# A change to a kernel

A Trainium2 kernel in raw Bass. Each change is traced through the code before it is run; then its result is given, and at the end why.

## The inputs

From the reference program:

~~~python
D_MODEL = 1024
BATCH = 1
SEQ = 256
DEPTH = 1
GRID_W = 64
CTX_LEN = 256
NORM_EPS = 1e-6
ROPE_BASE = 10000.0
MASK_VALUE = -1e30
DA_HEADS = 4
DA_HEAD_DIM = 64
Q_BLOCK = 128
WA_HEADS = 8
WA_KV_HEADS = 2
WA_GROUP = WA_HEADS // WA_KV_HEADS
WA_HEAD_DIM = 64
WINDOW = 128
BAND_BLOCK = WINDOW
QA_COLS = DA_HEADS * 2 * DA_HEAD_DIM
KA_COLS = DA_HEADS * 2 * DA_HEAD_DIM
VA_COLS = DA_HEADS * 2 * DA_HEAD_DIM
QB_COLS = WA_HEADS * WA_HEAD_DIM
KB_COLS = WA_KV_HEADS * WA_HEAD_DIM
VB_COLS = WA_KV_HEADS * WA_HEAD_DIM
IN_COLS = QA_COLS + KA_COLS + VA_COLS + QB_COLS + KB_COLS + VB_COLS
SPLIT_POINTS = [QA_COLS, QA_COLS + KA_COLS, QA_COLS + KA_COLS + VA_COLS,
                QA_COLS + KA_COLS + VA_COLS + QB_COLS,
                QA_COLS + KA_COLS + VA_COLS + QB_COLS + KB_COLS]
DA_OUT = DA_HEADS * 2 * DA_HEAD_DIM
WA_OUT = WA_HEADS * WA_HEAD_DIM
MIX_WIDTH = DA_OUT + WA_OUT
N_EXPERTS = 32
TOP_K = 4
D_EXPERT = 1024
SWIGLU_LIMIT = 7.0
MOBA_HEADS = 8
def setup_inputs(seed=0):
    out = dict(first_inputs(seed))
    for name, value in second_inputs(seed + 1).items():
        if name != "x":
            out[name + "_2"] = value
    return out
def setup_inputs(seed=0):
    import zlib
    import numpy as np
    out = dict(_drawn_inputs(seed))
    spreads = {}
    factors = {'norm1_g': 2.961,
     'lam_k1': 8.0,
     'lam_q2': 8.0,
     'sink': 64.0,
     'b_router': 3.815,
     'b_gate_up': 8.0,
     'b_down': 22.104,
     'norm_mem_2': 3.091,
     'ffn_conv_b_2': 3.446,
     'subln_g': 3.0,
     'swa_sinks_2': 4.478}
    for name, (base, spread) in spreads.items():
        noise = np.random.default_rng([zlib.crc32(name.encode()), seed]).standard_normal(out[name].shape)
        drawn = base * np.exp(spread * noise) if base else spread * noise
        out[name] = __import__('jax').numpy.asarray(drawn.astype(out[name].dtype))
    for name, factor in factors.items():
        out[name] = (out[name] * factor).astype(out[name].dtype)
    return out
~~~

## The kernel

This version passes the check below. Parts that the changes do not touch are left out, as marked.

~~~python
from contextlib import ExitStack
import numpy as np
import concourse.bass as bass
from concourse import mybir
F32 = mybir.dt.float32
F32R = mybir.dt.float32r
I32 = mybir.dt.int32
U32 = mybir.dt.uint32
ALU = mybir.AluOpType
ACT = mybir.ActivationFunctionType
AX = mybir.AxisListType
P = 128
D = 1024
# ... lines 14 to 52 left out
AT_X = 0
# ... lines 54 to 69 left out
AT_GMB, AT_GSW, AT_GME = 8192, 22272, 4096
AT_MERGED = 10240
AT_FT, AT_UB, AT_GELU, AT_FHI = 4096, 9728, 11776, 13312
# ... lines 73 to 100 left out
def build(nc, io, out):
    ctx = ExitStack()
    with ctx:
        def sb(name, shape, dt=F32):
            return ctx.enter_context(nc.sbuf_tensor(name, shape, dt))
        def sem(name):
            return ctx.enter_context(nc.semaphore(name))
# ... lines 108 to 195 left out
        xg, sgt, s_hot = buf(AT_XG, KC, 2 * SLOTS), buf(AT_SGT, T), buf(AT_S, TT, 2, SLOTS)
        sg_hot, esel = buf(AT_SG, TT, 2 * SLOTS), buf(AT_SEL, SLOTS)
        memT, bias = buf(AT_MEM, KC, T), buf(AT_BIAS, 8, 384)
        b_gu, b_dn = buf(AT_BGU, 2 * D_EXPERT), buf(AT_BDN, D)
        g_e, lin_e, sig_e, u_e, a_e = (buf(x, 512) for x in (AT_G, AT_LIN, AT_SIGM, AT_U, AT_A))
        aT_e, y_e = buf(AT_AT, 4, P), buf(AT_Y, 512)
        sq_m = buf(AT_PT + 1536, 2, T)
        w_scaled, w_shift = buf(AT_KME, KC, N_EXPERTS), buf(AT_KME + 256, KC, N_EXPERTS)
        x_tm, diag = buf(AT_X, TT, D), buf(AT_DIAG, TT, P)
        g2_diag, g2_rows = buf(AT_G2D, KC, P), buf(AT_G2, 512)
        final_row, post_row, last_row = buf(AT_GROW, D), buf(AT_POSTROW, D), buf(AT_LASTROW, D)
        unread_tm = {"mix": buf(AT_S2, D), "post": buf(AT_QMB, D), "last": buf(AT_H, D)}
        step_tm = {"post": buf(AT_GME, TT, D), "last": buf(AT_UB, TT, D)}
        h, k_me, v_me = buf(AT_H, KC, T), buf(AT_KME, 4, T), buf(AT_VME, TT, 512)
        q_mb, k_mb, v_mb = buf(AT_QMB, 4, T), buf(AT_KMB, 4, T), buf(AT_VMB, TT, 512)
        q_sw, k_sw, v_sw = buf(AT_QSW, 4, T), buf(AT_KSW, 2, T), buf(AT_VSW, TT, P)
        q_me = buf(AT_QME, 4, T)
        s_c, e_c = buf(AT_S2, 2, 2, T), buf(AT_E2, 2, 2, T)
        pT_c = [buf(AT_PT2 + 512 * b, 2, 2, P) for b in range(2)]
        oT = [q_mb, q_sw, q_me]
        gate = [buf(AT_GMB, KC, T), buf(AT_GSW, KC, T), buf(AT_GME, KC, T)]
        merged = buf(AT_MERGED, KC, T)
        fT = buf(AT_FT, FC, T)
        x_hi, h_lo = buf(AT_HI, KC, T, of=arena_r), buf(AT_H, KC, T, of=arena_r)
        merged_lo = buf(AT_MERGED, KC, T, of=arena_r)
        f_hi, f_lo = buf(AT_FHI, FC, T, of=arena_r), buf(AT_FT, FC, T, of=arena_r)
        u_gate = [buf(AT_UB + 1024 * b, 2, T) for b in range(2)]
        u_val = [buf(AT_UB + 1024 * b + 512, 2, T) for b in range(2)]
        gelu = buf(AT_GELU, 2, T)
        small_in, x_in, ctx_in, bucket_in = sem("small_in"), sem("x_in"), sem("ctx_in"), sem("bucket_in")
        slot_full = [sem(f"slot_full{i}") for i in range(RING)]
        ada_mm, moe_units = sem("ada_mm"), sem("moe_units")
        mem_in, bgu_in, bdn_in = sem("mem_in"), sem("bgu_in"), sem("bdn_in")
        bias_out, bias_in, sw_bias_in = sem("bias_out"), sem("bias_in"), sem("sw_bias_in")
        dve_chain = sem("dve_chain")
        ones_set, cs_zero, csig_set, cs_set, bgu_zero = (sem("ones_set"), sem("cs_zero"), sem("csig_set"),
                                                         sem("cs_set"), sem("bgu_zero"))
        brow_mm, brow_set = sem("brow_mm"), sem("brow_set")
        sq_set, sq_used = sem("sq_set"), sem("sq_used")
        ms_set, root_set = sem("ms_set"), sem("root_set")
        lam_set, lame_set, subln_set = sem("lam_set"), sem("lame_set"), sem("subln_set")
        ada_row, ada_t, ada_col = sem("ada_row"), sem("ada_t"), sem("ada_col")
        hx_x, hx_c, scaled1 = sem("hx_x"), sem("hx_c"), sem("scaled1")
        proj_mm, proj_dve, proj_act = sem("proj_mm"), sem("proj_dve"), sem("proj_act")
        sc_mm, max_set, exp_set, p_set = sem("sc_mm"), sem("max_set"), sem("exp_set"), sem("p_set")
        sinkexp_set = sem("sinkexp_set")
        pt_mm, pt_set, pv_mm, pv_set = sem("pt_mm"), sem("pt_set"), sem("pv_mm"), sem("pv_set")
        ov_set, osq_set, oms_set, oroot_set, yda_set = (sem("ov_set"), sem("osq_set"), sem("oms_set"),
                                                        sem("oroot_set"), sem("yda_set"))
        out_mm, x1_set = sem("out_mm"), sem("x1_set")
        router_set, consts_mm = sem("router_set"), sem("consts_mm")
        log_mm, log_set, top_set, tope_set, route_set = (sem("log_mm"), sem("log_set"), sem("top_set"),
                                                         sem("tope_set"), sem("route_set"))
        tm_set = sem("tm_set")
        rank_mm, most_set = sem("rank_mm"), sem("most_set")
        gt_mm, gt_set, bdn_set = sem("gt_mm"), sem("gt_set"), sem("bdn_set")
        g2_set, g2_mm, rows_in, x2_mm, z_set = (sem("g2_set"), sem("g2_mm"), sem("rows_in"), sem("x2_mm"),
                                                sem("z_set"))
        sum_set, diag_set, turn_mm, mo_mm = sem("sum_set"), sem("diag_set"), sem("turn_mm"), sem("mo_mm")
        w_hi_set, w_lo_set, part_mm, c_act = sem("w_hi_set"), sem("w_lo_set"), sem("part_mm"), sem("c_act")
        h_hi_set, h_lo_set = sem("h_hi_set"), sem("h_lo_set")
        mg_hi_set, mg_lo_set, f_hi_set, f_lo_set = (sem("mg_hi_set"), sem("mg_lo_set"), sem("f_hi_set"),
                                                    sem("f_lo_set"))
        kv_mm, kv_act, x1_mm, bias_mm = sem("kv_mm"), sem("kv_act"), sem("x1_mm"), sem("bias_mm")
        kvw_in = {"k": sem("keys_in"), "v": sem("values_in")}
# ... lines 261 to 267 stand in the diff
        quarter_in = {(q, i): sem(f"quarter_in{q}{i}") for q in (1, 2) for i in range(3)}
        gather_mm, x_ready, s_ready, sel_ready = sem("gather_mm"), sem("x_ready"), sem("s_ready"), sem("sel_ready")
        sg_ready, h_free, g_ready, sig_ready = sem("sg_ready"), sem("h_free"), sem("g_ready"), sem("sig_ready")
        u_ready, a_ready, at_mm, at_ready = sem("u_ready"), sem("a_ready"), sem("at_mm"), sem("at_ready")
        sgt_mm, sgt_ready, y_ready = sem("sgt_mm"), sem("sgt_ready"), sem("y_ready")
        more_done, shifted = sem("more_done"), sem("shifted")
        more_full = {at: sem(f"more_full{at}") for at in PAIRS}
        def units(stream, plan):
            at, out_ = 0, []
            for _, _, _, n_ in plan:
                out_.append(io[stream][at:at + P * n_].rearrange("(p n) -> p n", p=P))
                at += P * n_
            return out_
        w_gu, w_dn = io["w_gate_up"], io["w_down"]
        first, second, memory = units("first", FIRST), units("second", SECOND), units("memory", MEMORY)
        def unit_dst(index, src):
            return ring[:, index, 0:src.shape[1]]
        WIDE_FROM = U_MOD2 + 2
        WIDE = RING - RING1
        SLOT_1 = [u % RING1 if u < WIDE_FROM else RING1 + u - WIDE_FROM if u < WIDE_FROM + WIDE else (u - WIDE) % RING1
                  for u in range(U_MOE)]
        def filled(u):
            return 16 * SLOT_1[:u + 1].count(SLOT_1[u])
        def fills1(at):
            return SLOT_1.count(at)
        def last_in(at):
            return max(u for u in range(U_MOE) if SLOT_1[u] == at)
        def filled_c(c):
            at = SLOT_C[c % RING2]
            return 16 * (fills1(at) + (N_EXPERTS if at in PAIRS else 0) + c // RING2 + 1)
        JOBS = ([("qa", 0), ("qa", 1)] + [("ka", i) for i in range(4)] + [("va", i) for i in range(4)]
                + [("qb", 0), ("qb", 1), ("kb", 0), ("vb", 0), ("vt", 0)])
        ROPED = [i for i, (n, _) in enumerate(JOBS) if n[0] in "qk"]
        COPIED = [i for i, (n, _) in enumerate(JOBS) if n[0] in "kv"]
        EARLY = 10
        MEM_JOB = 4
        BIAS_JOB = 2
        COL_BANKS = (6, 4, 3, 2)
        ROW_BANKS = (5, 7)
        PARTS1 = [(U_IN + u, 512, m) for u in range(4) for m in range(4)] + [(U_IN + 4, 2 * P, m) for m in range(2)]
        N_PARTS1 = len(PARTS1)
        JOB_PARTS = ([(0, 1), (2, 3)] + [(4 + i,) for i in range(4)] + [(8 + i // 2 * 2, 9 + i // 2 * 2) for i in range(4)]
                     + [(12, 13), (14, 15), (16,), (17,), ()])
        LAST_JOB = [max(n for n, parts in enumerate(JOB_PARTS) if p in parts) for p in range(N_PARTS1)]
        def part1(p, of):
            u, width, m = PARTS1[p]
            return of[:, SLOT_1[u], 0:KC * width].rearrange("p (k n) -> p k n", k=KC)[:, :, P * m:P * m + P]
        def split_after(n):
            free = [p for p in range(HI_PARTS, N_PARTS1) if LAST_JOB[p - HI_PARTS] == n]
            return free
        def upto(jobs, n):
            return sum(j <= n for j in jobs)
        N_DA, N_AT = 8, 16
        def step_a(a):
            return (a // 4, a % 4) if a < N_DA else ((a - N_DA) % 2, (a - N_DA) // 2)
        def p_upto(a):
            return a + 1 if a < N_DA else N_DA + 2 * (a - N_DA + 1)
        TURNS = []
        for a in range(N_AT + 2):
            if 1 <= a <= N_AT:
                TURNS.append(("p", a - 1, 0))
                if a - 1 >= N_DA:
                    TURNS.append(("p", a - 1, 1))
        TURNS += [("y", 0, 0), ("y", 1, 0)]
        def turn(kind, a, c=0):
# ... lines 333 to 381 left out
        def chain(engine, done):
            count = [0]
            def link(ins):
                count[0] += 1
                ins.then_inc(done, 1)
                engine.wait_ge(done, count[0])
# ... lines 388 to 396 left out
        def _(sp):
            def load(u, dst, src):
# ... lines 399 to 403 left out
                sp.dma_start(dst, src).then_inc(slot_full[at], 16)
# ... lines 405 to 425 left out
                pair_of(0, w_gu[N_EXPERTS - 1, 1], slot_full)
                for q, e in ((1, N_EXPERTS - 2), (2, N_EXPERTS - 1)):
                    sp.wait_ge(moe_units, (N_EXPERTS - 1) * UNITS_EXPERT - 2 + q)
                    whole = ring[:, PAIRS[q]:PAIRS[q] + 2, :].rearrange("p a n -> p (a n)")
                    for i in range(4):
                        at = slice(SLOT // 2 * i, SLOT // 2 * i + SLOT // 2)
                        sp.dma_start(whole[:, at], w_dn[e][:, at]).then_inc(
                            quarter_in[q, i] if i < 3 else slot_full[PAIRS[q]], 16)
            sp.dma_start(xT, io["xT"]).then_inc(x_in, 16)
            sp.dma_start(hx[:, :, T:2 * T], io["ctxT"]).then_inc(ctx_in, 16)
            for u, src in enumerate(first):
                if u == U_IN + 4:
                    sp.dma_start(memT, io["memT"]).then_inc(mem_in, 16)
                load(u, unit_dst(SLOT_1[u], src), src)
                if u == U_OUT:
                    for at in (PAIRS[0], PAIRS[0] + 1):
                        sp.wait_ge(*freed[last_in(at)])
                    pair_of(0, w_gu[0, 0], slot_full)
            for q, src in ((1, w_gu[0, 1]), (2, w_gu[1, 0])):
                for at in (PAIRS[q], PAIRS[q] + 1):
                    sp.wait_ge(*freed[last_in(at)])
                pair_of(q, src, slot_full)
            sp.wait_ge(x1_mm, TT)
            for i in range(3):
                load_memory(i)
            sp.wait_ge(most_set, 1)
            count = sp.value_load(most_i[0:1, 0:1], min_val=0, max_val=T)
            sp.wait_ge(bias_mm, 1)
            sp.dma_start(final_row, io["rows"][:, 0, :]).then_inc(rows_in, 16)
            stream()
            with sp.If(count > SLOTS):
                with sp.Fori(1, ROUNDS_MORE + 1) as r:
                    with sp.Fori(0, N_EXPERTS) as e:
                        for q, src in ((0, w_gu[e, 0]), (1, w_gu[e, 1]), (2, w_dn[e])):
                            sp.wait_ge(moe_units, (r * N_EXPERTS + e) * UNITS_EXPERT + (q - 2))
                            pair_of(q, src, more_full)
                sp.wait_ge(moe_units, (ROUNDS_MORE + 1) * N_EXPERTS * UNITS_EXPERT)
            for c, src in enumerate(second):
                at = SLOT_C[c % RING2]
                if c < RING2:
                    sp.wait_ge(moe_units, UNITS_EXPERT * (N_EXPERTS - 1) + 1 + PAIRS.index(at // 2 * 2))
                else:
                    sp.wait_ge(*freed_c[c - RING2])
                sp.dma_start(unit_dst(at, src), src).then_inc(slot_full[at], 16)
            for t in range(TT):
                for half in range(2):
                    sp.wait_ge(o_set, 2 * t + half + 1)
                    at = slice(512 * half, 512 * half + 512)
                    sp.dma_start(out[:, t, at], x_tm[:, t, at]).then_inc(o_out, 16)
            sp.wait_ge(o_out, 16 * 2 * TT)
        def bias_loads(engine, group, landed):
            for qt in range(TT):
                keys, at = P * (qt + 1), P * qt
                for quad in range(4):
                    q_last = P * qt + 32 * quad + 31
                    src = bass.AP(bias_rows, 512 * 8 * group + T - 1 - q_last, [[1, 32], [512, 8], [1, keys]])
                    engine.dma_start(bias[32 * quad:32 * quad + 32, :, at:at + keys], src).then_inc(landed, 16)
        BIAS_LOADS = 4 * TT
        @block.gpsimd
        def _(pool):
            nc.gpsimd.memset(eps[:, 0:1], EPS).then_inc(ones_set, 1)
            nc.gpsimd.memset(eps[:, 1:2], 4 * EPS).then_inc(ones_set, 1)
            nc.gpsimd.memset(ones[:], 1.0).then_inc(ones_set, 1)
            nc.gpsimd.memset(cs, 0.0).then_inc(cs_zero, 1)
            pool.wait_ge(pv_mm, N_AT)
# ... lines 491 to 496 stand in the diff
                return nc.tensor.matmul(out_, lhsT, rhs, start=start, stop=stop, **kw)
            def sum_squares(norm, src, bank, width, k0=0, k1=KC):
                for k in range(k0, k1):
                    pe.wait_ge(sq_set, KC * norm + k + 1)
                    mm(ps[:, bank, 0:width], ones[:], src[:, k % 2, :], k == 0, k == KC - 1).then_inc(sq_used, 1)
            def keep_warm(bank, count):
                for _ in range(count):
                    mm(ps[:, bank, 0:T], ident, cos, True, True)
            pe.wait_ge(ones_set, 3)
            sum_squares(NORM1, sq, 7, 2 * T)
            def ada_rows(n, bank):
                u = n if n < 4 else U_MOD2 + n - 4
                w = slot(SLOT_1[u], KC)
                pe.wait_ge(slot_full[SLOT_1[u]], filled(u))
                if n:
                    pe.wait_ge(ada_row, n)
                for k in range(KC):
                    for j in range(4):
                        last = mm(ps[32 * j:32 * j + 32, bank, 0:P], cs[:, k, :], w[:, k, P * j:P * j + P],
                                  k == 0, k == KC - 1)
                last.then_inc(ada_mm, 1)
            def ada_turn(n, bank):
                pe.wait_ge(ada_row, n + 1)
                if n > 4:
                    pe.wait_ge(ada_col, n)
                nc.tensor.transpose(ps[:, bank, 0:P], modrow[:, n % 2, :], ident).then_inc(ada_t, 1)
            pe.wait_ge(cs_set, 1)
            for n in range(4):
                ada_rows(n, 5)
                ada_turn(n, COL_BANKS[n])
            keep_warm(0, 6)
            def split_product(o, hi, lo, x_hi_, x_lo_, first, last):
                mm(o, hi, x_hi_, first, False, skip_group_check=True)
                mm(o, hi, x_lo_, False, False, skip_group_check=True)
                return mm(o, lo, x_hi_, False, last, skip_group_check=True)
            def project(n):
                name, i = JOBS[n]
                if n >= 2:
                    pe.wait_ge(proj_dve, upto(ROPED, n - 2))
                    if upto(COPIED, n - 2):
                        pe.wait_ge(proj_act, upto(COPIED, n - 2))
                bank = ps[:, n % 2, :]
                if name == "vt":
                    pe.wait_ge(proj_act, upto(COPIED, n - 1))
                    for t in range(4):
                        last = nc.tensor.transpose(bank[:, P * t:P * t + P], vb_t[:, P * t:P * t + P], ident)
                    last.then_inc(proj_mm, 1)
                    return
                if name == "va":
                    p = JOB_PARTS[n][0]
                    pe.wait_ge(w_lo_set, p + 2)
                    u, _, m = PARTS1[p]
                    w_hi = w_high[:, p % HI_PARTS:p % HI_PARTS + 2].rearrange("p c k n -> p k c n")
                    w_lo = ring_r[:, SLOT_1[u], :].rearrange("p (k n) -> p k n", k=KC)[:, :, P * m:P * m + 2 * P]
                    for c in range(2):
                        t = 2 * (i % 2) + c
                        tok = slice(P * t, P * t + P)
                        for k in range(KC):
                            last = split_product(bank[:, T * c:T * c + T], hx_hi[:, k, tok], hx_lo[:, k, tok], w_hi[:, k],
                                                 w_lo[:, k], k == 0, k == KC - 1)
                else:
                    wide = T if name[0] == "q" else 2 * T
                    for c, p in enumerate(JOB_PARTS[n]):
                        w_hi, w_lo = part_hi(p), part1(p, ring_r)
                        pe.wait_ge(w_lo_set, p + 1)
# ... lines 562 to 882 left out
            for k in range(KC):
                if k >= 4:
                    pe.wait_ge(h_lo_set, 2 * KC + k - 3)
                for t in range(TT):
                    last = turned(x_tm, t, k)
# ... lines 888 to 1026 left out
            for t in range(TT):
                pe.wait_ge(diag_set, TT + t + 1)
                for k in range(KC):
                    if t and k >= 4:
                        pe.wait_ge(h_lo_set, 3 * KC + k - 3)
                    last = turned(x_tm, t, k)
# ... lines 1033 to 1056 left out
        def _(act):
# ... lines 1058 to 1065 left out
            def square(norm, k, dst, src, scale=1.0):
                if k >= 2:
                    act.wait_ge(sq_used, KC * norm + k - 1)
                A(dst, src, ACT.Square, scale=scale).then_inc(sq_set, 1)
# ... lines 1070 to 1159 left out
            def copy_memory(n):
                act.wait_ge(kv_mm, n + 1)
                kind, i, part_ = chunk(n)
                dst = k_me[:, n] if kind == "k" else v_me[:, part_, T * (i - 2):T * (i - 2) + T]
                A(dst, ps[:, 2, 0:T], ACT.Copy).then_inc(kv_act, 1)
# ... lines 1165 to 1290 left out
            def copy_c(n):
# ... lines 1292 to 1298 left out
                if name == "kvsw":
# ... lines 1300 to 1302 left out
                    dst, src = v_sw, ps[:, bank_c(n), T:2 * T].rearrange("p (a b) -> p a b", a=2)
                elif name == "vmb":
                    dst, src = v_mb[:, :, T * i:T * i + T], pair
                else:
                    to = {"qmb": q_mb, "kmb": k_mb, "qsw": q_sw, "qme": q_me}[name]
                    dst, src = to[:, 2 * i:2 * i + 2], pair
                A(dst, src, ACT.Copy).then_inc(c_act, 1)
            def square_tm(stage, n, src, total, scale=1.0):
                if n:
                    act.wait_ge(sum_set, n)
                A(unread_tm[stage].rearrange("p (a b) -> p a b", a=2), src, ACT.Square, scale=scale,
# ... lines 1314 to 1325 left out
                square_tm("mix", t, banks_tm(4 + 2 * t), sums_mix[:, 1, t:t + 1])
            for t in range(TT):
                act.wait_ge(z_set, t + 1)
                square_tm("mix", TT + t, halves(x_tm[:, t]), sums_mix[:, 0, t:t + 1])
            act.wait_ge(ms_set, 1)
            A(roots_mix[:], roots_mix[:], ACT.Sqrt).then_inc(root_set, 1)
            load_table(ACT.Exp)
            split_hi_part(HI_PARTS - 1)
            for k in range(KC):
                turned_hi(k, col("mix_pre"), 0)
            for n in range(C_EARLY):
                copy_c(n)
                if n + 2 <= C_EARLY:
                    split_hi(n + 2)
            def copy_turn_c(s):
                kind, j, qt, keys, heads = step_c(s)
                nk = keys // P
                act.wait_ge(c_pt, s + 1)
                if s >= 2:
                    act.wait_ge(c_pv, s - 1)
                A(pT_c[s % 2][:, 0:heads, 0:nk, :], ps[:, 2, 0:P * heads * nk].rearrange("p (a b c) -> p a b c", a=heads, b=nk),
                  ACT.Copy).then_inc(c_pts, 1)
            for a in range(N_C + 2):
                if a < N_C:
                    kind, j, qt, keys, heads = step_c(a)
                    b = a % 2
                    act.wait_ge(c_max, a + 1)
                    if a >= 2:
                        act.wait_ge(c_pt, a - 1)
                    for c in range(heads):
                        src = s_c[:, b, c, 0:keys] if kind < 2 else ps[:, 4 + 2 * b, 0:keys]
                        A(e_c[:, b, c, 0:keys], src, ACT.Exp, bias=negm[:, b, c:c + 1],
                          scale=MEM_SCALE if kind == 2 else 1.0, accum_out=esum[:, b, c:c + 1]).then_inc(c_exp, 1)
                    if kind == 1:
                        for c in range(heads):
                            A(esink[:, b, c:c + 1], col("swa_sink")[:, 2 * j + c:2 * j + c + 1], ACT.Exp,
                              bias=negm[:, b, c:c + 1]).then_inc(c_sink, 1)
                if c_filler(a) is not None:
                    split_hi(c_filler(a) + 1)
                    copy_c(c_filler(a))
                if 1 <= a <= N_C:
                    copy_turn_c(a - 1)
                if a >= 2:
                    kind, j, qt, keys, heads = step_c(a - 2)
                    act.wait_ge(c_pv, a - 1)
                    A(oT[kind][:, j, P * qt:P * qt + P], ps[:, 3, 0:P], ACT.Copy).then_inc(c_pvs, 1)
            load_table(ACT.Sqrt)
            act.dma_start(post_row, io["rows"][:, 1, :]).then_inc(rows_in, 16)
            act.dma_start(last_row, io["rows"][:, 2, :]).then_inc(rows_in, 16)
            split_hi(J_OUT + 1)
            for i in range(4):
                act.wait_ge(mg_set, 4 + i + 1)
                A(x_hi[:, 2 * i:2 * i + 2], merged[:, 2 * i:2 * i + 2], ACT.Copy).then_inc(mg_hi_set, 1)
            def root_tm(done, sums, roots, t, twice=0):
                act.wait_ge(sum_set, done)
                A(roots[:, t:t + 1], sums[:, t:t + 1], ACT.Sqrt, bias=eps[:, twice:twice + 1],
                  scale=(4.0 if twice else 1.0) / D).then_inc(root_set, 1)
            for n in range(2, 5):
                split_hi(J_OUT + n)
            for t in range(TT):
                if t:
                    act.wait_ge(part_mm, 2 * J_OUT + KC)
                else:
                    act.wait_ge(mo_mm, 1)
                square_tm("post", 2 * TT + t, banks_tm(4 + 2 * t), sums_post[:, t:t + 1], scale=0.5)
# ... lines 1391 to 1397 stand in the diff
            split_hi_part(2 * J_UP + 3)
            for k in range(KC):
                turned_hi(k, col("ffn_pre"), KC)
            def hidden_hi(n):
                act.wait_ge(f_set, n + 1)
                A(f_hi[:, 2 * n:2 * n + 2], fT[:, 2 * n:2 * n + 2], ACT.Copy).then_inc(f_hi_set, 1)
            for n in range(FC // 2):
                if n >= 2:
                    act.wait_ge(f_set, n - 1)
                for two in range(2):
                    act.wait_ge(part_mm, done(J_UP + 2 * n + two))
                    for c in range(2):
                        ch = FC * two + 2 * n + c
                        A((u_gate, u_val)[two][n % 2][:, c], ps[:, UP_BANK + 2 * (n % 2) + two, T * c:T * c + T], ACT.Identity,
                          bias=col("conv_b")[:, ch:ch + 1],
                          scale=col("conv_w")[:, 88 + ch:89 + ch]).then_inc(tap2_set, 1)
                    split_hi(J_UP + 2 * n + two + 2)
                act.wait_ge(conv_set, 2 * n + 1)
                if n >= 1:
                    act.wait_ge(f_set, n)
                A(gelu, u_gate[n % 2], ACT.Gelu_apprx_tanh).then_inc(gelu_set, 1)
                if n >= 1:
                    hidden_hi(n - 1)
            hidden_hi(FC // 2 - 1)
            for j in range(J_DN + 2, N_JOBS):
                split_hi(j)
            load_table(ACT.Sqrt)
            for t in range(TT):
                act.wait_ge(y_mm, t + 1)
                square_tm("last", 4 * TT + t, banks_tm(2 * t), sums_last[:, t:t + 1])
                root_tm(4 * TT + t + 1, sums_last, roots_last, t)
        @block.vector
        def _(dve):
            V = nc.vector
            link = chain(dve, dve_chain)
            dve.wait_ge(small_in, 16)
            lam4 = col("lam").rearrange("p (a b d) -> p a b d", a=2, b=2)
            link(V.tensor_tensor(lamw[:], lam4[:, :, 0], lam4[:, :, 1], ALU.mult))
            V.tensor_reduce(lamv[:, 0:2], lamw[:], AX.X, ALU.add).then_inc(lam_set, 1)
            dve.wait_ge(csig_set, 1)
            dve.wait_ge(cs_zero, 1)
            cvec = col("cvec").rearrange("p (k v) -> p k v", v=2)
            V.tensor_tensor(cs[:, :, 0:2], cvec, csig[:].rearrange("p (k v) -> p k v", v=2),
                            ALU.mult).then_inc(cs_set, 1)
            V.tensor_scalar(subln_s[:], col("subln"), 1.0 - LAM_INIT, None, ALU.mult).then_inc(subln_set, 1)
            neg_lam = lamv[:, 1:2]
            dve.wait_ge(root_set, 1)
            link(V.reciprocal(r1, rope1))
            for k in range(KC):
                V.tensor_tensor(hx[:, k, 0:T], xT[:, k], r1[:, 0:T], ALU.mult)
                last = V.tensor_tensor(hx[:, k, T:2 * T], hx[:, k, T:2 * T], r1[:, T:2 * T], ALU.mult)
            link(last)
            rinv = nrm[:, 0]
            def inverse_rms(norm):
                dve.wait_ge(root_set, norm + 1)
                link(V.reciprocal(rinv, nrm[:, 1]))
            def times(dst, src, g):
                return V.scalar_tensor_tensor(dst, src, g, rinv, ALU.mult, ALU.mult)
            def ada_columns(n, bank):
                dve.wait_ge(ada_t, n + 1)
                src = ps[:, bank, 0:P].rearrange("p (j v) -> p j v", j=4)[:, :, 0:2]
                b_mod = col("b_mod")[:, 4 * n:4 * n + 4].unsqueeze(2).to_broadcast([P, 4, 2])
                V.tensor_tensor(modcol[:, 4 * n:4 * n + 4, :], src, b_mod, ALU.add).then_inc(ada_col, 1)
            for n in range(4):
                ada_columns(n, COL_BANKS[n])
            dve.wait_ge(ada_col, 4)
            V.scalar_tensor_tensor(scale1[:], modcol[:, 8:16, :], 1.0,
                                   col("norm1_g").unsqueeze(2).to_broadcast([P, KC, 2]), ALU.add,
# ... lines 1466 to 1476 left out
            def modulated(k, half):
                at = slice(T * half, T * half + T)
                V.tensor_scalar(hx[:, k, at], hx[:, k, at], scale1[:, k, half:half + 1], modcol[:, k, half:half + 1],
                                ALU.mult, ALU.add).then_inc((hx_x, hx_c)[half], 1)
# ... lines 1481 to 1495 left out
            def rope(n):
                if n in ROPED:
# ... lines 1498 to 1510 left out
                    if name == "kb":
                        for kv in range(2):
                            rows_ = slice(HD * kv, HD * kv + HD)
                            for half in range(2):
                                last = V.tensor_tensor(kb[HD * half:HD * half + HD, kv, 0:T], rope1[rows_, 0:T],
                                                       shuf[rows_, 0:T], ALU.add)
                    else:
                        dst = (qa if name == "qa" else qb)[:, 2 * i:2 * i + 2] if nt == 2 else ka[:, i:i + 1, 0:T]
                        last = V.tensor_tensor(dst, wide(rope1[:, 0:w]), wide(shuf[:, 0:w]), ALU.add)
# ... lines 1520 to 1528 left out
            def maxima(a):
# ... lines 1530 to 1533 left out
                if a >= N_DA:
                    far = banks[:, :, P:2 * P] if qt == 0 else banks[:, :, 0:P]
                    link(V.tensor_tensor(far, far, col("wmask")[:, P * qt:P * qt + P].unsqueeze(1).to_broadcast([P, 2, P]),
                                         ALU.add))
# ... lines 1538 to 1544 left out
            def normalise(s):
                b = s % 2
                dve.wait_ge(exp_set, 2 * (s + 1))
                if s < N_DA:
# ... lines 1549 to 1551 left out
                    V.scalar_tensor_tensor(e_a[:, b, 0], e_a[:, b, 0], rsum[:, b, 0:1], e_a[:, b, 1], ALU.mult,
                                           ALU.add).then_inc(p_set, 1)
                else:
                    dve.wait_ge(sinkexp_set, 2 * (s - N_DA + 1))
                    link(V.tensor_tensor(tot[:], esum[:, b], esink[:, b], ALU.add))
# ... lines 1557 to 1560 left out
            for a in range(N_AT + 1):
# ... lines 1562 to 1565 left out
                if a == 0:
                    dve.wait_ge(lame_set, 1)
                    link(V.tensor_tensor(lamv[:, 0:1], lamv[:, 3:4], lamv[:, 2:3], ALU.subtract))
                    link(V.tensor_scalar(lamv[:, 1:2], lamv[:, 0:1], -LAM_INIT, None, ALU.add))
# ... lines 1570 to 1574 left out
                if a in (6, 10):
# ... lines 1576 to 1578 left out
                    link(V.tensor_reduce(part_, heads(o_sq), AX.X, ALU.add))
                    V.tensor_scalar(part_, part_, 1.0 / P, EPS, ALU.mult, ALU.add).then_inc(oms_set, 1)
# ... lines 1581 to 1591 left out
            link(V.scalar_tensor_tensor(scale2[:], modcol[:, 32:40, 0], 1.0, col("norm2_g"), ALU.add, ALU.mult))
# ... lines 1593 to 1595 left out
            for n in (4, 2, 1):
                last = V.tensor_tensor(w_shift[:, 0:n], w_shift[:, 0:n], w_shift[:, n:2 * n], ALU.add)
# ... lines 1598 to 1601 left out
            for m in range(KC):
                dve.wait_ge(out_mm, m // 2 + 1)
                V.scalar_tensor_tensor(xT[:, m], ps[:, m // 2 % 2, T * (m % 2):T * (m % 2) + T], modcol[:, 16 + m, 0:1],
                                       xT[:, m], ALU.mult, ALU.add).then_inc(x1_set, 1)
                if m == 1:
                    dve.wait_ge(sq_set, KC * NORM2 + 2)
                    V.tensor_tensor(squares, x1_sq[:, 0], x1_sq[:, 1], ALU.add).then_inc(sq_used, 1)
                elif m % 2:
                    for k in (m - 1, m):
                        dve.wait_ge(sq_used, KC * NORM2 + k - 1)
                        dve.wait_ge(sq_set, KC * NORM2 + k + 1)
                        V.tensor_tensor(squares, squares, x1_sq[:, k], ALU.add).then_inc(sq_used, 1)
                if m == 1:
# ... lines 1615 to 1619 left out
                    V.tensor_tensor(router_c[:], ps[:, 2, 0:N_EXPERTS], col("b_router"), ALU.add)
# ... lines 1621 to 1626 left out
            for t in range(TT):
                last = V.scalar_tensor_tensor(logits[:, t], ps[:, 3, 32 * t:32 * t + 32], roots_2[:, t:t + 1], router_c[:],
                                              ALU.mult, ALU.add)
# ... lines 1630 to 1644 left out
            for t in range(TT):
                last = V.tensor_reduce(chosen[:, t], pick[:, t].rearrange("p k e -> p e k"), AX.X, ALU.add)
# ... lines 1647 to 1655 left out
            for t in range(TT):
                last = V.tensor_reduce(gates[:, t, 0:N_EXPERTS], pick[:, t].rearrange("p k e -> p e k"), AX.X, ALU.add)
# ... lines 1658 to 1660 left out
            link(V.scalar_tensor_tensor(rank[:, :, 0:N_EXPERTS], ps[:, 3, 128:192].rearrange("p (a b) -> p a b", a=TT), 1.0,
                                        chosen[:], ALU.add, ALU.mult))
            link(V.tensor_scalar(rank[:, :, 0:N_EXPERTS], rank[:, :, 0:N_EXPERTS], -1.0, None, ALU.add))
# ... lines 1664 to 1679 left out
            def hidden_act(n, freed, after=None):
# ... lines 1681 to 1688 left out
                V.scalar_tensor_tensor(u_e, lin_e, 1.0, g_e, ALU.add, ALU.mult).then_inc(u_ready, 1)
# ... lines 1690 to 1692 left out
            def more_dve(r):
                V.tensor_scalar(rank[:], rank[:], -float(SLOTS), None, ALU.add).then_inc(shifted, 1)
# ... lines 1695 to 1759 left out
            for t in range(TT):
                dve.wait_ge(sum_set, t + 1)
                V.tensor_tensor(halves(x_tm[:, t]), banks_tm(4 + 2 * t), halves(final_row), ALU.mult).then_inc(z_set, 1)
            dve.wait_ge(sum_set, 2 * TT)
            V.tensor_scalar(roots_mix[:, 1], sums_mix[:, 1], 1.0 / D, EPS, ALU.mult, ALU.add)
            link(V.tensor_scalar(eps_mix[:], sums_mix[:, 1], EPS / D, EPS * EPS, ALU.mult, ALU.add))
            V.scalar_tensor_tensor(roots_mix[:, 0], sums_mix[:, 0], 1.0 / D, eps_mix[:], ALU.mult,
                                   ALU.add).then_inc(ms_set, 1)
# ... lines 1768 to 1779 left out
            for t in range(TT):
                V.tensor_scalar(x_tm[:, t], x_tm[:, t], roots_mix[:, 1, t:t + 1], None, ALU.mult)
# ... lines 1782 to 1784 left out
            def maxima_c(a):
# ... lines 1786 to 1791 left out
                    link(V.stream_shuffle(flat, flat, reverse32))
                dve.wait_ge(c_sc, a + 1)
                src = banks
                if kind < 2:
                    src = s_c[:, b, :, 0:keys]
                    link(V.scalar_tensor_tensor(src, banks, QK_SCALE, bias[:, 2 * j:2 * j + 2, P * qt:P * qt + keys],
                                                ALU.mult, ALU.add))
                link(V.tensor_reduce(mx[:, b, 0:heads], src, AX.X, ALU.max))
                if kind == 1:
                    link(V.tensor_tensor(mx[:, b], mx[:, b], col("swa_sink")[:, 2 * j:2 * j + 2], ALU.max))
                V.tensor_scalar(negm[:, b, 0:heads], mx[:, b, 0:heads], -MEM_SCALE if kind == 2 else -1.0, None,
                                ALU.mult).then_inc(c_max, 1)
            def normalise_c(s):
                kind, j, qt, keys, heads = step_c(s)
                b = s % 2
                dve.wait_ge(c_exp, sum(step_c(x)[4] for x in range(s + 1)))
                total = esum[:, b, 0:heads]
                if kind == 1:
                    dve.wait_ge(c_sink, 2 * (s - 15))
                    link(V.tensor_tensor(tot[:], esum[:, b], esink[:, b], ALU.add))
                    total = tot[:]
                link(V.reciprocal(rsum[:, b, 0:heads], total))
                for c in range(heads):
                    last = V.tensor_scalar(e_c[:, b, c, 0:keys], e_c[:, b, c, 0:keys], rsum[:, b, c:c + 1], None, ALU.mult)
                last.then_inc(c_p, 1)
            part = [buf(AT_E2 + 512 * b, 2, T) for b in range(2)]
            def merge(n):
                b, i = n // 4, n % 4
                chunks = slice(2 * i, 2 * i + 2)
                dve.wait_ge(br_mm, n + 1)
                src = ps[:, n % 2, :].rearrange("p (a b) -> p a b", a=2)
                dst = gate[0][:, chunks] if b == 0 else part[n % 2]
                V.scalar_tensor_tensor(dst, gate[b][:, chunks], 1.0, src, ALU.add, ALU.mult).then_inc(br_used, 1)
                if b:
                    dve.wait_ge(br_used, n + 1)
                    if b == 2:
                        dve.wait_ge(mg_set, n - 7)
                    V.tensor_tensor(merged[:, chunks], (gate[0] if b == 1 else merged)[:, chunks], part[n % 2],
                                    ALU.add).then_inc(mg_set, 1)
            def merged_low(i):
                dve.wait_ge(mg_hi_set, i + 1)
                V.tensor_tensor(merged_lo[:, 2 * i:2 * i + 2], merged[:, 2 * i:2 * i + 2],
                                x_hi[:, 2 * i:2 * i + 2].bitcast(F32), ALU.subtract).then_inc(mg_lo_set, 1)
            for a in range(N_C + 1):
                if a < N_C:
                    maxima_c(a)
                if a >= 1:
                    normalise_c(a - 1)
                if c_filler(a) is not None:
                    split_lo(c_filler(a) + 1)
                if a >= BR_STEP:
                    merge(a - BR_STEP)
            for n in range(N_C + 1 - BR_STEP, 12):
                merge(n)
                if n == 5:
                    split_lo(J_OUT + 1)
                if n >= 9:
                    merged_low(n - 9)
            merged_low(3)
            for n in range(3):
                split_lo(J_OUT + n + 2)
            def step_of(stage, t, bank, roots, row, done, at=slice(0, D)):
                part_ = step_tm[stage][:, t, at]
                if at.stop - at.start == D:
# ... lines 1856 to 1862 stand in the diff
                dve.wait_ge(root_set, NORM_MIX + 2 + t)
                link(V.reciprocal(roots_post[:, t:t + 1], roots_post[:, t:t + 1]))
                step_of("post", t, 4 + 2 * t, roots_post, post_row, x3_set)
            split_lo_part(2 * J_UP + 2)
            for t in range(TT):
                dve.wait_ge(root_set, NORM_MIX + 2 + TT + t)
                link(V.reciprocal(roots_ffn[:, t:t + 1], roots_ffn[:, t:t + 1]))
                V.tensor_scalar(diag[:, t], ident, roots_ffn[:, t:t + 1], None, ALU.mult).then_inc(diag_set, 1)
            for k in range(KC):
                turned_lo(k, col("ffn_pre"), 3 * KC)
            split_lo_part(2 * J_UP + 3)
            def product(n):
                dve.wait_ge(gelu_set, n + 1)
                dve.wait_ge(conv_set, 2 * n + 2)
                V.tensor_tensor(fT[:, 2 * n:2 * n + 2], gelu, u_val[n % 2], ALU.mult).then_inc(f_set, 1)
            def hidden_lo(n):
                dve.wait_ge(f_hi_set, n + 1)
                V.tensor_tensor(f_lo[:, 2 * n:2 * n + 2], fT[:, 2 * n:2 * n + 2],
                                f_hi[:, 2 * n:2 * n + 2].bitcast(F32), ALU.subtract).then_inc(f_lo_set, 1)
            for n in range(FC // 2):
                for two in range(2):
                    u = (u_gate, u_val)[two][n % 2]
                    for tap, late in ((1, 1), (0, 2)):
                        for c in range(2):
                            ch = FC * two + 2 * n + c
                            src = ps[:, UP_BANK + 2 * (n % 2) + two, T * c:T * c + T]
                            if tap:
                                dve.wait_ge(tap2_set, 4 * n + 2 * two + 2)
                            last = V.scalar_tensor_tensor(u[:, c, late:T], src[:, 0:T - late],
                                                          col("conv_w")[:, 44 * tap + ch:44 * tap + ch + 1], u[:, c, late:T],
                                                          ALU.mult, ALU.add)
                        if tap:
                            link(last)
                        else:
                            last.then_inc(conv_set, 1)
                    split_lo(J_UP + 2 * n + two + 2)
                if n >= 1:
                    product(n - 1)
                if n >= 2:
                    hidden_lo(n - 2)
            product(FC // 2 - 1)
            hidden_lo(FC // 2 - 2)
            hidden_lo(FC // 2 - 1)
            for j in range(J_DN + 2, N_JOBS):
                split_lo(j)
            for t in range(TT):
                dve.wait_ge(root_set, NORM_MIX + 2 + 2 * TT + t)
                link(V.reciprocal(roots_last[:, t:t + 1], roots_last[:, t:t + 1]))
                for half in range(2):
                    step_of("last", t, 2 * t, roots_last, last_row, o_set, slice(512 * half, 512 * half + 512))
def chunks_first(v):
    return np.asarray(v).reshape(-1, P).T
def features_first(x):
    return np.ascontiguousarray(np.asarray(x)[0].T.reshape(KC, P, T).transpose(1, 0, 2))
def everywhere(v):
    return np.broadcast_to(np.asarray(v).reshape(1, -1), (P, np.asarray(v).size))
def shape_constants():
    f = np.float32
    p = np.arange(P)
    tok = np.arange(T)
    nf = HD // 4
    inv = (f(10000.0) ** (-np.arange(nf, dtype=f) / f(nf))).astype(f)
    row = (p % HD) < HD // 2
    pos = np.where(row[:, None], (tok // GRID_W)[None], (tok % GRID_W)[None]).astype(f)
    angle = (pos * inv[p % nf][:, None]).astype(f)
# ... lines 1928 to 1956 left out
    for name, src in (("b_mod", "b_mod"), ("norm1_g", "norm1_g"), ("norm2_g", "norm2_g"),
                      ("mix_pre", "norm_mix_pre_2"), ("ffn_pre", "norm_ffn_pre_2"),
                      ("mem_g", "norm_mem_2"), ("subln", "subln_g"),
                      ("conv_w", "ffn_conv_w_2"), ("conv_b", "ffn_conv_b_2")):
# ... lines 1961 to 1964 left out
    for name, src in (("sink", "sink"), ("swa_sink", "swa_sinks_2"), ("b_router", "b_router")):
# ... lines 1966 to 1993 left out
~~~

## The check

Each version is built for the chip and then run in the instruction-level simulator with its race detector on. The run must end, and the outputs must be finite and agree with the reference within bounds. A version can fail by a data race, a semaphore race, a deadlock, NaN or inf, wrong values, a read of memory that it has not written, or a refusal by the build. The simulator fills memory that was never written with NaN and refuses most reads of bytes that still belong to an earlier tile.

## Change 1, to the kernel above

~~~diff
--- before.py
+++ after.py
@@ -261,7 +261,7 @@
         c_sc, c_max, c_exp, c_sink, c_p = sem("c_sc"), sem("c_max"), sem("c_exp"), sem("c_sink"), sem("c_p")
         c_pt, c_pts, c_pv, c_pvs = sem("c_pt"), sem("c_pts"), sem("c_pv"), sem("c_pvs")
         br_mm, br_used, mg_set = sem("br_mm"), sem("br_used"), sem("mg_set")
-        x3_set = sem("x3_set")
+        x3_set, mix_step, first_x3 = sem("x3_set"), sem("mix_step"), sem("first_x3")
         tap2_set, conv_set, gelu_set, f_set = (sem("tap2_set"), sem("conv_set"),
                                                       sem("gelu_set"), sem("f_set"))
         y_mm, o_set, o_out = sem("y_mm"), sem("o_set"), sem("o_out")
@@ -491,6 +491,8 @@
             nc.gpsimd.memset(b_gu, 0.0).then_inc(bgu_zero, 1)
             pool.wait_ge(c_max, 8)
             bias_loads(pool, 1, sw_bias_in)
+            pool.wait_ge(mix_step, 1)
+            nc.gpsimd.tensor_tensor(x_tm[:, 0], x_tm[:, 0], step_tm["post"][:, 0], ALU.add).then_inc(first_x3, 1)
         @block.tensor
         def _(pe):
             def mm(out_, lhsT, rhs, start, stop, **kw):
@@ -1391,7 +1393,7 @@
                 root_tm(2 * TT + t + 1, sums_post, roots_post, t, twice=1)
             split_hi_part(2 * J_UP + 2)
             for t in range(TT):
-                act.wait_ge(x3_set, t + 1)
+                act.wait_ge(x3_set if t else first_x3, 1)
                 square_tm("post", 3 * TT + t, halves(x_tm[:, t]), sums_ffn[:, t:t + 1])
                 root_tm(3 * TT + t + 1, sums_ffn, roots_ffn, t)
             load_table(ACT.Gelu_apprx_tanh)
@@ -1856,7 +1858,11 @@
                     src, dst, g = banks_tm(bank), halves(part_), halves(row)
                 else:
                     src, dst, g = ps[:, bank + at.start // 512, :], part_, row[:, at]
-                link(V.scalar_tensor_tensor(dst, src, roots[:, t:t + 1], g, ALU.mult, ALU.mult))
+                ins = V.scalar_tensor_tensor(dst, src, roots[:, t:t + 1], g, ALU.mult, ALU.mult)
+                if stage == "post" and t == 0:
+                    ins.then_inc(mix_step, 1)
+                    return
+                link(ins)
                 V.tensor_tensor(x_tm[:, t, at], x_tm[:, t, at], part_, ALU.add).then_inc(done, 1)
             dve.wait_ge(rows_in, 48)
             for t in range(TT):
~~~

### Trace

1. Hunks in order.
 - Semaphores: `mix_step` and `first_x3` are added beside `x3_set`.
 - Pool: after `bias_loads(pool, 1, sw_bias_in)`, a wait on `mix_step` 1, then an add `x_tm[:, 0] += step_tm["post"][:, 0]` that increments `first_x3`.
 - ACT: the wait before the ffn square becomes `first_x3` 1 for t=0 and `x3_set` 1 for t=1.
 - DVE: `step_of("post", 0, ...)` puts `mix_step` on the scaling op and returns, with no `link` and no add.

2. Semaphore values. `mix_step`: one increment, at stage "post", t=0; "last" with t=0 does not match the test. `first_x3`: one increment by Pool. `x3_set`: previously 2, now 1, from t=1 alone. The printed waits are `first_x3` ≥ 1 at t=0 and `x3_set` ≥ 1 at t=1, since `x3_set if t else first_x3` picks by t. Does any other reader want `x3_set` 2? No printed line does; the PE parts after the mix are partly left out and are not guessed at.

3. Can the waits form a circle? DVE at t=0 waits on `root_set` NORM_MIX+2, which ACT gives in the "post" loop, before any wait on `first_x3`. DVE issues the scaling, then goes to t=1, whose root ACT also gives in that same earlier loop. Pool needs only `c_max` 8 and its earlier waits, all of them before the merge phase. Its new wait is the last of its block, so nothing later on Pool is held back. ACT then gets `first_x3`, then `x3_set`, and the ffn roots release DVE. No cycle appears.

4. Does Pool see finished operands? `ins.then_inc(mix_step, 1)` sits on the instruction that writes `part_`, and an increment attached to an engine instruction fires on completion. `step_tm["post"][:, 0]` spans arena columns 4096 to 5119 and is fully written, since `at` is the whole of D and `dst` is `halves(part_)`. The older writes of `x_tm[:, 0]`, such as `V.tensor_scalar(x_tm[:, t], x_tm[:, t], roots_mix[:, 1, t:t + 1], ...)`, are far ahead on DVE, with many completion waits from `link` in between. PE's reads of `x_tm` for the mixer's transposes had to be ordered before the former DVE add; that order reaches Pool through DVE and `mix_step`.

5. The lost `link` after the scaling op: who relied on it? The add directly behind it did, and that add has left DVE for t=0. `chain` counts in Python, so `count[0]` and `dve_chain` both skip one and stay equal. The next DVE op is the reciprocal of `roots_post[:, 1:2]`, a different column. The t=1 scaling writes columns 5120 to 6143 and adds into `x_tm[:, 1]`, 1024 to 2047. Both are disjoint from Pool's 0 to 1023 and 4096 to 5119. `split_lo_part(2 * J_UP + 2)` follows; its body is left out, though it existed in the same place and serves weight parts.

6. Who touches Pool's bytes next? ACT's square of `x_tm[:, 0]` waits on `first_x3`. Its root increments `root_set`; DVE waits for NORM_MIX+2+TT before building `diag`, and PE waits on `diag_set` TT+1 before turning `x_tm`, so PE's reads stand behind the Pool write. `fT` begins at `AT_FT` 4096, the same bytes as `step_tm["post"]`: does a write to `fT` overtake Pool's read? `product(0)` follows DVE's wait for that root, hence follows `first_x3`. The "last" add into `x_tm[:, 0]` comes later still, and the output DMA waits on `o_set`.

7. PSUM: the t=0 scaling reads banks 4 and 5, and no DVE wait follows it immediately. ACT's t=1 square reads banks 6 and 7 meanwhile. PE's printed next use follows `diag_set`, which depends on `mix_step` through Pool, ACT and `root_set`. So the read is ordered there without `link`.

8. Legality: all three Pool operands are fp32 SBUF views of [128, 1024]; none is in PSUM, which the Trainium skill forbids to GpSimd. A GpSimd `tensor_tensor` add is an ordinary operation, elementwise in fp32, so the values stay the same. The in-place output has the same pattern as its first input. Pool's preceding instructions in the block are DMA starts to `bias`, other bytes, so the skill's warning about consecutive Pool instructions across cores does not bite; operands also stay on their own partitions. Sharing ports with DVE costs time only. Two more semaphores on a printed set of roughly 140 plus the ring's should still fit, unless the left-out lines hold many.

9. Nothing found fails. The riskiest access is Pool's in-place write of `x_tm[:, 0]`, opened by `ins.then_inc(mix_step, 1)` and closed for readers by `act.wait_ge(x3_set if t else first_x3, 1)`. The remaining doubt is an unseen wait for `x3_set` at 2. The forecast is a pass.

Verdict before the run: it passes the check (chance of passing: 88 in 100).

### Result

The version passed the check. It also gave the right result on a Trainium2 chip.

## Why change 1 passed

A near version failed with a semaphore race:

~~~text
SemaphoreRace: Activation (I-8267) waits for semaphore $208 x3_set >= 1, which can be met by Pool (I-345) (incremented it to 1) and also by DVE (I-9913) (incremented it to 2): on hardware the wait may pass after either.
~~~

From that version to this one:

~~~diff
--- before.py
+++ after.py
@@ -262,5 +262,5 @@
         c_pt, c_pts, c_pv, c_pvs = sem("c_pt"), sem("c_pts"), sem("c_pv"), sem("c_pvs")
         br_mm, br_used, mg_set = sem("br_mm"), sem("br_used"), sem("mg_set")
-        x3_set, mix_step = sem("x3_set"), sem("mix_step")
+        x3_set, mix_step, first_x3 = sem("x3_set"), sem("mix_step"), sem("first_x3")
         tap2_set, conv_set, gelu_set, f_set = (sem("tap2_set"), sem("conv_set"),
                                                       sem("gelu_set"), sem("f_set"))
@@ -493,5 +493,5 @@
             bias_loads(pool, 1, sw_bias_in)
             pool.wait_ge(mix_step, 1)
-            nc.gpsimd.tensor_tensor(x_tm[:, 0], x_tm[:, 0], step_tm["post"][:, 0], ALU.add).then_inc(x3_set, 1)
+            nc.gpsimd.tensor_tensor(x_tm[:, 0], x_tm[:, 0], step_tm["post"][:, 0], ALU.add).then_inc(first_x3, 1)
         @block.tensor
         def _(pe):
@@ -1394,5 +1394,5 @@
             split_hi_part(2 * J_UP + 2)
             for t in range(TT):
-                act.wait_ge(x3_set, t + 1)
+                act.wait_ge(x3_set if t else first_x3, 1)
                 square_tm("post", 3 * TT + t, halves(x_tm[:, t]), sums_ffn[:, t:t + 1])
                 root_tm(3 * TT + t + 1, sums_ffn, roots_ffn, t)
~~~

The place most likely to break is the pair of waits in ACT's ffn loop. The x3 update now has two writers on two engines: Pool adds into `x_tm[:, 0]`, DVE into `x_tm[:, 1]`, and nothing orders one add after the other, or DVE's add after ACT's first wait. `mix_step` orders Pool only behind DVE's scaling op for t=0, and DVE goes on to t=1 without waiting for Pool.

Here each add therefore gets its own semaphore. The line `act.wait_ge(x3_set if t else first_x3, 1)` gives ACT one: `first_x3` is incremented by Pool alone, `x3_set` by DVE alone, once each.

The near version let Pool increment `x3_set` too and kept `act.wait_ge(x3_set, t + 1)`. Its message names the result: the wait for `x3_set >= 1` can be met by Pool (I-345) or DVE (I-9913). Had DVE's t=1 add come first, ACT would have squared `x_tm[:, 0]` before Pool's sum was in it. That wrong read is not run.

In the kernel before the change both increments came from DVE, in its order, so value 1 meant t=0. The deciding rule, that a wait's count must not be reachable by an increment ordered neither after the wait nor after the increments it counts, fits the message.

The trace in hindsight. Step 2 decided it: one increment for each semaphore, with the wait picking by t; step 6 followed the wait through `root_set` and `diag_set`. Step 2 did not say why a shared `x3_set` would fail.

Step 7 is false in "no DVE wait follows it immediately": the next DVE line is the loop's `dve.wait_ge(root_set, NORM_MIX + 2 + t)` at t=1. That wait is for ACT's root and not for the scaling's completion, so the step's conclusion stands. Its words "reads banks 6 and 7 meanwhile" hold as a possible overlap: `square_tm("post", 2 * TT + t, banks_tm(4 + 2 * t), ...)` at t=1 comes after the t=0 root that releases the scaling, and the bank sets differ either way.

Steps 2, 5 and 8 leaned on left-out lines: other readers of `x3_set`, the body of `split_lo_part`, and the semaphore total. The pass settles the hidden-wait doubt and the build limit.

To carry over. When one of several counted updates moves to another engine, check whether each increment that a wait does not count is still ordered after that wait or after the increments it counts; if not, let the wait name a semaphore which only its own producer increments.
